# A change to a kernel

A Trainium2 kernel in Tile for eight cores. Each change is traced through the code before it is run; then its result is given, and at the end why.

## The inputs

From the reference program:

~~~python
D_MODEL = 2048
BATCH = 1
SEQ = 256
DEPTH = 1
CHUNK = 64
Q_BLOCK = 128
FOX_HEADS = 8
FOX_HEAD_DIM = 128
FOX_WIDTH = FOX_HEADS * FOX_HEAD_DIM
HG_HEADS = 8
HG_KEY_DIM = 128
HG_VAL_DIM = 128
HG_KW = HG_HEADS * HG_KEY_DIM
HG_VW = HG_HEADS * HG_VAL_DIM
PEER_HEADS = 8
PEER_NKEYS = 128
PEER_EXPERTS = PEER_NKEYS * PEER_NKEYS
PEER_DKEY = 256
PEER_HALF = PEER_DKEY // 2
PEER_TOPK = 16
PEER_TOK_BLOCK = 128
EPS = 1e-6
SPLIT_SIZES = (FOX_WIDTH, FOX_WIDTH, FOX_WIDTH, FOX_HEADS,
               HG_KW, HG_KW, HG_VW, HG_VW,
               D_MODEL, D_MODEL)
N_IN = sum(SPLIT_SIZES)
kernel_name = "fox_hgrn2_peer_gated_hybrid"
_drawn_inputs = setup_float32
def setup_float32(seed: int = 0) -> dict:
    key = jax.random.key(0)
    ks = jax.random.split(key, 16)
    f32 = jnp.float32
    nrm = lambda k, shape, s: (jax.random.normal(k, shape, f32) * s)
    return {
        "x": nrm(ks[0], (BATCH, SEQ, D_MODEL), 1.0),
        "norm1_g": 1.0 + nrm(ks[1], (DEPTH, D_MODEL), 0.02),
        "w_in": nrm(ks[2], (DEPTH, D_MODEL, N_IN), D_MODEL ** -0.5),
        "fox_f_bias": 2.0 + nrm(ks[3], (DEPTH, FOX_HEADS), 0.1),
        "hg_lb_logits": nrm(ks[4], (DEPTH + 1, HG_KW), 0.1),
        "hg_norm_g": 1.0 + nrm(ks[5], (DEPTH, HG_VW), 0.02),
        "w_a_up": nrm(ks[6], (DEPTH, FOX_WIDTH, D_MODEL), FOX_WIDTH ** -0.5),
        "w_b_up": nrm(ks[7], (DEPTH, HG_VW, D_MODEL), HG_VW ** -0.5),
        "w_o": nrm(ks[8], (DEPTH, D_MODEL, D_MODEL), D_MODEL ** -0.5),
        "norm2_g": 1.0 + nrm(ks[9], (DEPTH, D_MODEL), 0.02),
        "peer_wq": nrm(ks[10], (DEPTH, D_MODEL, PEER_HEADS * PEER_DKEY), D_MODEL ** -0.5),
        "peer_keys": nrm(ks[11], (DEPTH, PEER_HEADS, 2, PEER_NKEYS, PEER_HALF), PEER_HALF ** -0.5),
        "peer_u": nrm(ks[12], (DEPTH, PEER_EXPERTS, D_MODEL), D_MODEL ** -0.5),
        "peer_v": nrm(ks[13], (DEPTH, PEER_EXPERTS, D_MODEL), (PEER_HEADS * PEER_TOPK) ** -0.5),
        "norm_f_g": 1.0 + nrm(ks[14], (D_MODEL,), 0.02),
    }
def setup_float32(seed=0):
    import zlib
    import numpy as np
    out = dict(_drawn_inputs(seed))
    spreads = {}
    factors = {'norm1_g': 4.518,
     'fox_f_bias': 3.882,
     'hg_lb_logits': 8.0,
     'hg_norm_g': 21.357,
     'norm2_g': 64.0,
     'norm_f_g': 7.763}
    for name, (base, spread) in spreads.items():
        noise = np.random.default_rng([zlib.crc32(name.encode()), seed]).standard_normal(out[name].shape)
        drawn = base * np.exp(spread * noise) if base else spread * noise
        out[name] = __import__('jax').numpy.asarray(drawn.astype(out[name].dtype))
    for name, factor in factors.items():
        out[name] = (out[name] * factor).astype(out[name].dtype)
    return out
def setup_inputs():
    return {k: jnp.asarray(v).astype(jnp.bfloat16) for k, v in setup_float32(0).items()}
~~~

## The kernel

This version passes the check below. Parts that the changes do not touch are left out, as marked.

~~~python
from contextlib import ExitStack
import numpy as np
import ml_dtypes
import concourse.bass as bass
import concourse.tile as tile
from concourse import mybir
BF = mybir.dt.bfloat16
F32 = mybir.dt.float32
U8 = mybir.dt.uint8
U32 = mybir.dt.uint32
ALU = mybir.AluOpType
AF = mybir.ActivationFunctionType
AX = mybir.AxisListType
RG = [list(range(8))]
EPS = 1e-6
NEG = -1.0e30
S4, S8 = 24, 7
ALL = ("core_a", "core_b", "hbm")
def input_shard_spec():
    return {
        "hg_lb_logits": (None, ALL),
        "hg_norm_g": (None, ALL),
# ... lines 23 to 32 left out
def _tables():
    idx = np.arange(128)
    ident = np.eye(128)
    sel = np.zeros((128, 64))
    sel[idx, idx % 16] = 1
    sel[idx, 32 + 16 + idx % 16] = 1
    cm = np.where(idx[None] <= idx[:, None], 0.0, NEG)
    tri = (idx[:, None] <= idx[None]).astype(np.float32)
    cb = np.concatenate([ident, np.tile(idx[None], (128, 1)), cm, tri, sel], axis=1).astype(ml_dtypes.bfloat16)
# ... lines 42 to 49 left out
def kernel(tc, ins, outs):
    E = mybir.EngineType
    with tc.manual_schedule(engines={E.PE, E.Activation, E.DVE, E.SP, E.Pool}):
        _body(tc, ins, outs)
def _body(tc, ins, outs):
# ... lines 55 to 58 left out
    V, S, G, T = nc.vector, nc.scalar, nc.gpsimd, nc.tensor
    class Exchange:
        def __init__(self, dests):
            self.cm = tc.collective(replica_groups=RG, shared_outs=[d for d in dests], sems=len(dests))
            self.cc = self.cm.__enter__()
            self.n = 0
        def send(self, o, i, kind, pat, sizes=None):
            sem = self.cc.sems[self.n]
            self.n += 1
            inc = self.cc.remote_dma_broadcast_einops(o, i, remote_sem=sem, sizes=sizes, **{kind: pat})
            return sem, inc, o
        def wait(self, h):
            self.cc.wait_inc(h[0], h[1], acquire=[h[2]])
        def close(self):
            self.cm.__exit__(None, None, None)
    with ExitStack() as top:
        const = top.enter_context(tc.sbuf_pool(name="const", bufs=1))
        psum = top.enter_context(tc.psum_pool(name="psum", bufs=1))
        long = top.enter_context(tc.sbuf_pool(name="long", bufs=1))
        big = top.enter_context(tc.sbuf_pool(name="big", bufs=1))
        nbig = [0]
        def slot(shape, dt=BF, tag="s4", bufs=S4):
            nbig[0] += 1
            return big.tile(shape, dt, name=f"{tag}_{nbig[0]}", tag=tag, bufs=bufs)
        def s8(shape, dt=BF):
            return slot(shape, dt, "s8", S8)
        nps = [0]
        def ps(shape, dt=F32, tag="ps", bufs=6):
            nps[0] += 1
            return psum.tile(shape, dt, name=f"ps{nps[0]}", tag=tag, bufs=bufs)
        epa = ExitStack()
        pa = epa.enter_context(tc.sbuf_pool(name="pa", bufs=1, side="right"))
        cb = const.tile([128, 576], BF, name="cb")
        cu = pa.tile([128, 5, 128], U8, name="cu")
        ident, iota, cmask = (cb[:, i * 128 : i * 128 + 128] for i in range(3))
        sel = [cb[:, 512:544], cb[:, 544:576]]
        loads = []
        def ld(out, in_, win=0, after=None):
            h = nc.sync.dma_start(out=out, in_=in_)
            for name in ([loads[-win]] if win else []) + ([after.ins.name] if after is not None else []):
                tc.add_manual_dep(
                    h.ins, name,
                    mybir.DependencyInfo(mybir.DependencyClass.Sync, mybir.DependencyReason.DATA),
                    reason="bounds the loads in flight",
                )
            loads.append(h.ins.name)
# ... lines 105 to 108 left out
        g1n = pa.tile([16, 128], BF, name="g1n")
        S.dma_start(out=g1n[:], in_=ins["norm1_g"][0].rearrange("(k p) -> k p", p=128))
        ld(xn[:, 1, :], x0[128:256, :])
        lbl = pa.tile([128, 2], BF, name="lbl")
        S.dma_start(out=lbl[:], in_=ins["hg_lb_logits"][:, :].rearrange("l k -> k l"))
        fb = pa.tile([128, 1], BF, name="fb")
        S.dma_start(out=fb[:], in_=ins["fox_f_bias"][:, :].to_broadcast([128, 1]))
        pid = nc.sync.partition_id()
        w0 = ins["w_in"][0].rearrange("(k p) n -> p k n", p=128)
        W = {}
        def wload(name, off, stride, n, win=0):
            t = slot([128, 16, n]) if n == 128 else s8([128, 16, n])
            for h in range(1 if n < 256 else 2):
                ks = slice(0, 16) if n < 256 else slice(h * 8, h * 8 + 8)
                ld(t[:, ks, :], w0[:, ks, bass.ds(pid * stride + off, n)], win=win)
            W[name] = t
# ... lines 125 to 127 left out
        wfv = pa.tile([128, 16, 129], BF, name="w_fv")
# ... lines 129 to 134 left out
        gbc = pa.tile([128, 128], BF, name="gbc")
# ... lines 136 to 141 left out
        ld(wb[:], ins["w_b_up"][0].rearrange("(k p) n -> p k n", p=128), win=2)
        u0 = ins["peer_u"][0]
        v0 = ins["peer_v"][0]
        UN = {}
        PT = (1,)
        def uload(i, after=None):
            UN[i] = slot([128, 2048])
            u = u0[i * 128 : i * 128 + 128, :]
            if i not in PT:
                uv = u.rearrange("(m j) (a f) -> a j m f", m=4, a=4)
                for a in range(4):
                    ld(
                        UN[i][a * 32 : a * 32 + 32, :].rearrange("p (m f) -> p m f", m=4), uv[a],
                        win=0 if after is not None else 8, after=after if a == 0 else None,
                    )
            else:
                ld(UN[i][:], u, win=5 if i == 1 else 2, after=after)
        UT = {}
        def uhalf(i, g, act):
            if g == 0:
                UT[i] = slot([128, 16, 128])
            tp = ps([128, 8, 128], BF, tag="tr", bufs=2)
            un = UN[i][:].rearrange("p (q k) -> p k q", k=16)
            for k in range(8):
                T.transpose(tp[:, k, :], un[:, g * 8 + k], ident)
            if act:
                S.copy(UT[i][:, g * 8 : g * 8 + 8, :], tp[:])
            else:
                V.tensor_copy(UT[i][:, g * 8 : g * 8 + 8, :], tp[:])
        def ublocks(i):
            UT[i] = slot([128, 8, 128, 2])
            V.transpose(
                UT[i][:].rearrange("p k j s -> p (k j s)").bitcast(U32).rearrange("p (k m j) -> p m k j", k=8, m=4),
                UN[i][:].bitcast(U32).rearrange("p (m q k) -> p m k q", m=4, k=8),
            )
        def ut(i, k):
            return UT[i][:, k, :] if i in PT else UT[i][:, k // 2, :, k % 2]
        xo = long.tile([128, 2, 256], BF, name="xo")
        g2 = long.tile([128, 2], BF, name="g2")
        kn = long.tile([128, 2, 128], BF, name="kn")
        oaA = slot([128, 8, 256])
        obA = slot([128, 8, 256])
        mgA = [slot([128, 8, 256]) for _ in range(2)]
        hiA = [slot([128, 8, 256]) for _ in range(2)]
        ssA = long.tile([8, 256], F32, name="ssA")
        x1A = long.tile([128, 8, 64], BF, name="x1A")
        X1 = Exchange([oaA[:], obA[:], mgA[0][:], mgA[1][:], hiA[0][:], hiA[1][:], ssA[:], x1A[:]])
        neghalf = const.tile([128, 2], F32, name="neghalf")
        G.memset(neghalf[:], -0.5)
        onesf = const.tile([128, 128], F32, name="onesf")
        G.memset(onesf[:], 1.0)
        ones = const.tile([128, 1], BF, name="ones")
        G.memset(ones[:], 1.0)
        one_t = pa.tile([128, 256], F32, name="one_t")
        G.memset(one_t[:], 1.0)
        AT = pa.tile([128, 3, 128], BF, name="AT")
        G.memset(AT[:], 0.0)
        identf = const.tile([128, 128], F32, name="identf")
        G.tensor_copy(identf[:], ident)
        trif = pa.tile([128, 128], F32, name="trif")
        G.tensor_copy(trif[:], cb[:, 384:512])
        ident2 = const.tile([128, 128], BF, name="ident2")
        iota8 = const.tile([128, 128, 8], BF, name="iota8")
        S.preload_act_table_set("sigmoid_and_others")
        junk = slot([128, 2048])
        ss1 = pa.tile([128, 2], F32, name="ss1")
        for tt in range(2):
            S.activation(junk[:], xn[:, tt, :], AF.Square, accum_out=ss1[:, tt : tt + 1])
        g1p = ps([128, 16], BF)
        g1T = pa.tile([128, 16], F32, name="g1T")
        hT = s8([128, 16, 256])
        ms1 = pa.tile([128, 2], F32, name="ms1")
        rstd = pa.tile([128, 2], F32, name="rstd")
        for tt in range(2):
# ... lines 216 to 232 left out
        lbd = pa.tile([128, 1], F32, name="lbd")
        V.tensor_tensor(lbd[:], lbl[:, 0:1], lbl[:, 1:2], ALU.subtract)
        lb = pa.tile([128, 1], F32, name="lb")
        S.activation(lb[:], lbd[:], AF.Sigmoid)
        oml = pa.tile([128, 1], F32, name="oml")
        V.tensor_scalar(oml[:], lb[:], -1.0, 1.0, ALU.mult, ALU.add)
        noml = pa.tile([128, 1], F32, name="noml")
        V.tensor_scalar(noml[:], lb[:], 1.0, None, ALU.subtract)
        fbf = pa.tile([128, 1], F32, name="fbf")
        V.tensor_copy(fbf[:], fb[:])
        def z_cols(w, c0=0):
            p = ps([128, 256])
            for k in range(16):
                T.matmul(p[:], lhsT=w[:, k, c0 : c0 + 128], rhs=hT[:, k, :], start=k == 0, stop=k == 15)
            return p
        def z_rows(w, n):
            p = ps([128, 2, n])
            for tt in range(2):
                for k in range(16):
                    T.matmul(
                        p[:, tt, :], lhsT=hT[:, k, tt * 128 : tt * 128 + 128], rhs=w[:, k, :n],
                        start=k == 0, stop=k == 15,
                    )
            return p
        phf = ps([128, 256])
        rstdh = pa.tile([128, 2], F32, name="rstdh")
        dg = pa.tile([128, 2, 128], F32, name="dg")
# ... lines 260 to 268 left out
        rbc = pa.tile([128, 256], F32, name="rbc")
        V.tensor_copy(rbc[:], rbp[:])
        zhf = pa.tile([128, 256], F32, name="zhf")
        V.tensor_tensor(zhf[:], phf[:], rbc[:], ALU.mult)
        sgf = pa.tile([128, 256], F32, name="sgf")
# ... lines 274 to 276 left out
        fg = pa.tile([128, 256], F32, name="fg")
        V.tensor_scalar(fg[:], sgf[:], oml[:], lb[:], ALU.mult, ALU.add)
        kin = pa.tile([128, 256], F32, name="kin")
        V.tensor_scalar(kin[:], sgf[:], noml[:], oml[:], ALU.mult, ALU.add)
        p = z_cols(W["hq"])
        zhq = pa.tile([128, 256], F32, name="zhq")
        V.tensor_tensor(zhq[:], p[:], rbc[:], ALU.mult)
        sgq = pa.tile([128, 256], F32, name="sgq")
        S.activation(sgq[:], zhq[:], AF.Sigmoid)
        S.preload_act_table_set("natural_log_exp_and_others")
        logf = pa.tile([128, 256], F32, name="logf")
        S.activation(logf[:], fg[:], AF.Ln)
        b = pa.tile([128, 256], F32, name="b")
        V.tensor_tensor_scan(b[:], one_t[:], logf[:], 0.0, ALU.mult, ALU.add)
        th = {}
        def gate_z(nme, ct):
            if nme not in th:
                th[nme] = (
                    slot([128, 2, 256], F32, "s2", 4),
                    slot([128, 2, 256], F32, "s2", 4),
                )
            p = z_cols(W[nme], ct * 128)
            V.tensor_tensor(th[nme][0][:, ct, :], p[:], rbc[:], ALU.mult)
        def gate_t(nme, ct):
            z, t = th[nme]
            S.activation(t[:, ct, :], z[:, ct, :], AF.Tanh, scale=0.5)
# ... lines 303 to 305 left out
        zf = pa.tile([128, 2], F32, name="zf")
        V.tensor_tensor(zf[:], pfv[:, :, 128], rstd[:], ALU.mult)
        V.tensor_scalar(zf[:], zf[:], fbf[:], None, ALU.add)
        az = pa.tile([128, 2], F32, name="az")
# ... lines 310 to 312 left out
        zneg = pa.tile([128, 2], F32, name="zneg")
        V.tensor_scalar(zneg[:], zf[:], -1.0, 0.0, ALU.mult, ALU.max)
        qin = pa.tile([128, 256], F32, name="qin")
        G.tensor_tensor(qin[:], zhq[:], sgq[:], ALU.mult)
        G.tensor_copy(iota8[:], iota.unsqueeze(2).to_broadcast([128, 128, 8]))
        fv = pa.tile([128, 2, 128], BF, name="fv")
        for tt in range(2):
            S.activation(fv[:, tt, :], pfv[:, tt, 0:128], AF.Copy, scale=rstd[:, tt : tt + 1])
        nlf = pa.tile([128, 2], F32, name="nlf")
        nlb = pa.tile([128, 2, 128], F32, name="nlb")
        LV = (128, 64, 32, 16, 8)
        DE = s8([128, 7, 256], F32)
        EE = s8([128, 7, 256], F32)
        XX = slot([128, 7, 256])
        def blk(ap, h):
            return ap.rearrange("p (n s h) -> p n s h", s=2, h=h)
# ... lines 329 to 350 left out
        qT = pa.tile([128, 256], BF, name="qT")
# ... lines 352 to 359 left out
        kT = pa.tile([128, 256], BF, name="kT")
        V.scalar_tensor_tensor(kT[:], p[:], 128.0**-0.5, rbc[:], ALU.mult, ALU.mult)
        SP = ps([128, 384])
# ... lines 363 to 384 left out
        for tt in (1, 0):
            n = 128 * (tt + 1)
            nm = pa.tile([128, 1], F32, name=f"nm{tt}")
            V.tensor_reduce(nm[:], spv[tt], axis=AX.X, op=ALU.max, negate=True)
            pes[tt] = pa.tile([128, 256], F32, name=f"pe{tt}")
            lss[tt] = pa.tile([128, 1], F32, name=f"ls{tt}")
            S.activation(pes[tt][:, :n], spv[tt], AF.Exp, bias=nm[:], accum_out=lss[tt][:])
        def score(m):
            V.copy_predicated(AT[:, 0:2, :], cu[:, m, :].unsqueeze(1).to_broadcast([128, 2, 128]), pl0[:, 0:2, :] if m == 4 else pls[m // 2][:, m % 2])
        score(0)
        score(1)
        for tt in (1, 0):
            n = 128 * (tt + 1)
            rl = pa.tile([128, 1], F32, name=f"rl{tt}")
            V.reciprocal(rl[:], lss[tt][:])
            nms[tt] = pa.tile([128, 256], BF, name=f"pn{tt}")
# ... lines 401 to 403 left out
        pT = pa.tile([128, 3, 128], BF, name="pT")
        ptp = ps([128, 3, 128], BF, tag="tr", bufs=2)
        for tt in (1, 0):
            for kt in range(tt + 1):
                T.transpose(ptp[:, tt + kt, :], nms[tt][:, kt * 128 : kt * 128 + 128], ident)
        V.tensor_copy(pT[:], ptp[:])
        score(4)
        V.tensor_copy(AT[:, 2, :], pl0[:, 2, :])
        hv = pa.tile([128, 2, 128], BF, name="hv")
        for tt in range(2):
            V.tensor_scalar(hv[:, tt, :], phi[:, tt, :], rstd[:, tt : tt + 1], None, ALU.mult)
        def z_hg(tt):
            p = ps([128, 128])
            for k in range(16):
                T.matmul(
                    p[:], lhsT=hT[:, k, tt * 128 : tt * 128 + 128], rhs=W["hg"][:, k, :],
                    start=k == 0, stop=k == 15,
                )
            return p
# ... lines 423 to 427 left out
        oa = pa.tile([128, 256], BF, name="oa")
# ... lines 429 to 431 left out
        thg = pa.tile([128, 2, 128], F32, name="thg")
        zg = pa.tile([128, 2, 128], F32, name="zg")
        gs = pa.tile([128, 2, 128], F32, name="gs")
        for tt in range(2):
# ... lines 436 to 441 left out
        sso = pa.tile([128, 2], F32, name="sso")
        for tt in range(2):
            S.activation(junk[:, :128], po[:, tt, :], AF.Square, accum_out=sso[:, tt : tt + 1])
        V.tensor_scalar(sso[:], sso[:], 1.0 / 128, EPS, ALU.mult, ALU.add)
        ro = pa.tile([128, 2], F32, name="ro")
        G.tensor_tensor(ro[:], sso[:], neghalf[:], ALU.pow)
        ob = pa.tile([128, 2, 128], BF, name="ob")
        obp = ps([128, 256], BF, tag="tr", bufs=2)
        for tt in range(2):
            V.scalar_tensor_tensor(gs[:, tt, :], thg[:, tt, :], 1.0, zg[:, tt, :], ALU.add, ALU.mult)
            V.scalar_tensor_tensor(ob[:, tt, :], po[:, tt, :], ro[:, tt : tt + 1], gs[:, tt, :], ALU.mult, ALU.mult)
        gate_t("ga", 0)
# ... lines 454 to 456 left out
        for tt in range(2):
            T.transpose(obp[:, tt * 128 : tt * 128 + 128], ob[:, tt, :], ident)
        obT = pa.tile([128, 256], BF, name="obT")
# ... lines 460 to 469 left out
        gate_t("gb", 1)
        X1.wait(h_oa)
        X1.wait(h_ob)
        def up(w, oA, ct):
            p = ps([128, 256])
            for r in range(8):
                T.matmul(
                    p[:], lhsT=w[:, r, ct * 128 : ct * 128 + 128], rhs=oA[:, r, :],
                    start=r == 0, stop=r == 7,
                )
            return p
        h_mg, m1 = [], []
        for ct in range(2):
            m1.append(pa.tile([128, 256], F32, name=f"m1{ct}"))
            p = up(wa, oaA, ct)
            V.scalar_tensor_tensor(m1[ct][:], th["ga"][1][:, ct, :], 1.0, p[:], ALU.add, ALU.mult)
        for ct in range(2):
            m2 = pa.tile([128, 256], F32, name=f"m2{ct}")
            p = up(wb, obA, ct)
            V.scalar_tensor_tensor(m2[:], th["gb"][1][:, ct, :], 1.0, p[:], ALU.add, ALU.mult)
            mg = pa.tile([128, 256], BF, name=f"mg{ct}")
# ... lines 491 to 496 left out
        for h in h_mg:
            X1.wait(h)
        g2h = long.tile([128, 2], F32, name="g2h")
        V.tensor_scalar(g2h[:], g2[:], 0.5, None, ALU.mult)
        wq = s8([128, 16, 256])
        wqv = ins["peer_wq"][0].rearrange("(p k) n -> p k n", k=16)
        for h in range(2):
            ld(wq[h * 64 : h * 64 + 64], wqv[h * 64 : h * 64 + 64], after=mg_done if h == 0 else None)
        pb = top.enter_context(tc.sbuf_pool(name="pb", bufs=1, side="right", reuse_waits="tile"))
        x1s = pb.tile([128, 8, 64], BF, name="x1s")
        sq = pb.tile([128, 2, 256], BF, name="sq")
        px, h_hi = [ps([128, 256]) for _ in range(2)], []
        def residual(dt):
            for tt in range(2):
                T.matmul(
                    px[dt][:, tt * 128 : tt * 128 + 128], lhsT=xo[:, tt, dt:256:2], rhs=ident2[:],
                    start=False, stop=False,
                )
        def wo_part(dt, ct):
            for r in range(8):
                T.matmul(
                    px[dt][:], lhsT=wo[:, ct * 8 + r, dt:256:2], rhs=mgA[ct][:, r, :],
                    start=ct == 0 and r == 0, stop=ct == 1 and r == 7,
                )
        def x1_out(dt):
            hi = pb.tile([128, 256], BF, name=f"hi{dt}")
            hi_done = V.tensor_scalar(hi[:], px[dt][:], g2h[:, dt : dt + 1], None, ALU.mult)
            S.activation(sq[:, dt, :], px[dt][:], AF.Square, scale=0.5)
            h_hi.append(X1.send(hiA[dt][:], hi[:], "repeat", "R (i k) f -> S (R i) k f", {"k": 8}))
            V.tensor_scalar(
                x1s[:].rearrange("p s (d t r) -> p d t s r", d=2, t=2)[:, dt],
                px[dt][:].rearrange("p (t s r) -> p t s r", t=2, s=8),
                0.5, None, ALU.mult,
            )
            return hi_done
# ... lines 532 to 544 left out
        ssr = pb.tile([1, 256], F32, name="ssr")
# ... lines 546 to 548 left out
        for h in (*h_hi, h_ss, h_x1):
            X1.wait(h)
        X1.close()
        kTk = long.tile([128, 2, 128], BF, name="kTk")
# ... lines 553 to 556 left out
        qh = pb.tile([128, 2, 256], BF, name="qh")
        ql = pb.tile([128, 2, 256], BF, name="ql")
# ... lines 559 to 573 left out
        gf = pb.tile([32, 2048], BF, name="gf")
        ld(gf[:], ins["norm_f_g"][None, :].to_broadcast([32, 2048]))
        Vt = {}
        def vload(i, h):
            if h == 0:
                Vt[i] = slot([128, 2048])
            c = slice(h * 1024, h * 1024 + 1024)
            ld(Vt[i][:, c], v0[i * 128 : i * 128 + 128, c], win=3)
        for i in range(3):
            vload(i, 0)
        rt = pb.tile([128, 96], BF, name="rt")
        GR = s8([128, 2, 8, 256])
        Gr = [GR[:, t] for t in range(2)]
        FO = s8([128, 2, 2048])
        rcv = [pb.tile([128, 2, 512], BF, name=f"rcv{dc}") for dc in range(3)]
        rl0 = pb.tile([128, 512], BF, name="rl0")
        rl1 = [pb.tile([128, 256], BF, name=f"rl1{h}") for h in range(2)]
        rfA = pb.tile([128, 2, 1], F32, name="rfA")
        X2 = Exchange(
            [rt[:], Gr[0], Gr[1]]
            + [rcv[dc][:].rearrange("p a b -> p (a b)") for dc in range(3)]
            + [rl0[:], rl1[0][:], rl1[1][:]]
            + [FO[:, :, c : c + 256] for c in range(0, 2048, 256)]
            + [rfA[:]]
        )
        r2tp = ps([128, 2])
        for tt in range(2):
            T.matmul(r2tp[:, tt : tt + 1], lhsT=ssA[:, tt * 128 : tt * 128 + 128], rhs=onesf[:8, 0:1], start=True, stop=True)
        r2t = pb.tile([128, 2], F32, name="r2t")
# ... lines 603 to 605 left out
        for tt in range(2):
# ... lines 607 to 612 left out
        d2 = pb.tile([128, 2, 128], F32, name="d2")
        for tt in range(2):
            G.tensor_scalar(d2[:, tt, :], identf[:], r2t[:, tt : tt + 1], None, ALU.mult)
        r2b = pb.tile([128, 256], F32, name="r2b")
        rsrc = pb.tile([16, 8, 96], BF, name="rsrc")
        R = [dict() for _ in range(2)]
        def rt_tile(name, shape, dt=F32):
            for tt in range(2):
                R[tt][name] = pb.tile(shape, dt, name=f"{name}{tt}")
        rt_tile("sc", [128, 2, 128])
        rt_tile("mx", [128, 2, 16])
        rt_tile("mi", [128, 2, 16], U32)
        rt_tile("s2", [128, 2, 128])
        rt_tile("mif", [128, 2, 16], BF)
        rt_tile("cand", [128, 16, 16])
        rt_tile("bv", [128, 16])
        rt_tile("pos", [128, 16], U32)
        rt_tile("cd2", [128, 256])
        rt_tile("ab", [128, 2, 16], U32)
        rt_tile("abf", [128, 2, 16], BF)
        rt_tile("nm", [128, 1])
        rt_tile("ge", [128, 16])
# ... lines 635 to 638 left out
        def route():
# ... lines 640 to 674 left out
            def places(c, e):
                for tt in range(2):
                    e.tensor_tensor(
                        R[tt][f"oh{c}"][:],
                        iota[:, :16].unsqueeze(1).to_broadcast([128, 16, 16]),
                        R[tt]["abf"][:, c, :].unsqueeze(2).to_broadcast([128, 16, 16]),
                        ALU.is_equal,
                    )
            def picked(c, tt, e):
                oh = R[tt][f"oh{c}"]
                e.tensor_tensor(oh[:], oh[:], R[tt]["mif"][:, c, :].unsqueeze(1).to_broadcast([128, 16, 16]), ALU.mult)
            def indices(c, tt):
                with nc.allow_low_precision(reason="integers up to 127"):
                    V.tensor_reduce(R[tt]["pk"][:, c, :], R[tt][f"oh{c}"][:], axis=AX.X, op=ALU.add)
# ... lines 689 to 712 left out
            for tt in range(2):
# ... lines 714 to 719 left out
                )
            X2.wait(X2.send(rt[:], rsrc[:], "rearrange", "R p S f -> S (R p) f"))
            yield
            OJ = s8([128, 4, 128, 8])
            OI = s8([128, 4, 128, 8])
            Gs = s8([128, 2, 8, 256])
            def bc(j, q):
                return rt[:, j * 32 + q * 8 : j * 32 + q * 8 + 8].unsqueeze(1).to_broadcast([128, 128, 8])
            def onehot(t, j, q):
                V.tensor_tensor(t[:, q], iota8[:], bc(j, q), ALU.is_equal)
            def weigh(q, e):
                e.tensor_tensor(OI[:, q], OI[:, q], bc(2, q), ALU.mult)
            def gates(h):
                gsv = Gs[:, h].rearrange("p s (i r) -> p r s i", r=16)
                for g in range(4):
                    gp = ps([128, 4, 128])
                    for j in range(4):
                        t = h * 16 + g * 4 + j
                        T.matmul(
                            gp[:, j, :], lhsT=OJ[:, t // 8, :, t % 8], rhs=OI[:, t // 8, :, t % 8],
                            start=True, stop=True,
                        )
                    S.copy(gsv[:, g * 4 : g * 4 + 4].rearrange("p t s i -> p t (s i)"), gp[:])
                X2.wait(X2.send(Gr[h], Gs[:, h], "rearrange", "R p S f -> S p R f"))
            for q in range(2):
                onehot(OJ, 1, q)
                onehot(OI, 0, q)
                weigh(q, V)
            yield
            gates(0)
            yield
            onehot(OI, 0, 2)
            weigh(2, G)
# ... lines 753 to 756 left out
            yield
            onehot(OJ, 1, 3)
            yield
            gates(1)
            yield
        steps = route()
        H = s8([128, 16, 256])
        hz = {}
        def hid(i, ks):
            i2, ii = divmod(i, 2)
            if i not in hz:
                hz[i] = hz[i - 1] if ii else ps([128, 2, 256])
            p = hz[i]
            for k in ks:
                T.matmul(
                    p[:, ii, :], lhsT=ut(i, k), rhs=hiA[k % 2][:, k // 2, :],
                    start=k == 0, stop=k == 15,
                )
        zs = {}
        def hid_scale(i2):
            zs[i2] = slot([128, 2, 256], F32, "s2", 4)
            r2v = r2b[:].unsqueeze(1).to_broadcast([128, 2, 256])
            if i2 < 6:
                S.copy(zs[i2][:], hz[i2 * 2][:])
                G.tensor_tensor(zs[i2][:], zs[i2][:], r2v, ALU.mult)
            else:
                V.tensor_tensor(zs[i2][:], hz[i2 * 2][:], r2v, ALU.mult)
        def hid_act(i2):
            S.activation(H[:, i2 * 2 : i2 * 2 + 2, :], zs[i2][:], AF.Gelu_apprx_tanh)
        A = s8([128, 16, 256])
        hv5 = H[:].rearrange("p i (t q r) -> p t i q r", t=2, q=8)
        av5 = A[:].rearrange("p i (t q r) -> p t i q r", t=2, q=8)
        def gate(t, i0, n):
            isl = slice(i0, i0 + n)
            grv = Gr[t].rearrange("p q (i r) -> p i q r", r=16)
            V.tensor_tensor(av5[:, t, isl], hv5[:, t, isl], grv[:, isl], ALU.mult)
        def step():
            next(steps, None)
        mid = {9: [None], 13: [None]}
        plan = {
            0: [2, 3, None, 4, 5], 1: [None, 6], 2: [7], 3: [None, 8, 9, None], 9: [10, 11, 12, 13], 10: [None, 14],
            13: [15, None], 14: [None, None], 15: [None],
        }
        def run_plan(qs):
            for q in qs:
                if q is None:
                    step()
                else:
                    ublocks(q)
        step()
        for i in range(16):
            if i + 1 in PT:
                uhalf(i + 1, 0, True)
            hid(i, range(8))
# ... lines 811 to 834 left out
            if i == 14:
                gate(0, 8, 4)
        hid_act(7)
        for _ in steps:
            pass
        gate(0, 12, 2)
        gate(0, 14, 2)
        gate(1, 0, 4)
        gate(1, 4, 4)
        gate(1, 8, 4)
        gate(1, 12, 4)
        ssf = pb.tile([32, 8], F32, name="ssf")
        fj = pb.tile([32, 256], BF, name="fj")
        rf = pb.tile([32, 1], F32, name="rf")
        def resid(dc):
            pp = [ps([32, 256]) for _ in range(2)]
            for h in range(2):
                for dt in range(2):
                    T.matmul(
                        pp[h][:].rearrange("p (c d) -> p d c", d=2)[:, dt],
                        lhsT=x1A[:, dc * 2 + h, dt * 32 : dt * 32 + 32], rhs=ident, start=dt == 0, stop=False,
                    )
            return pp
        def vpart(tt, c0, n):
            p = ps([128, n])
            for i in range(16):
                T.matmul(
                    p[:], lhsT=A[:, i, tt * 128 : tt * 128 + 128], rhs=Vt[i][:, c0 : c0 + n],
                    start=i == 0, stop=i == 15,
                )
            return p
        def total(pp, h, tt, src):
            T.matmul(pp[h][:], lhsT=sel[tt], rhs=src, start=False, stop=tt == 1)
        def norm_out(pp, dc, hs):
            fins = {h: slot([32, 256], BF, "fin", 4) for h in hs}
            def square(h):
                S.activation(fj[:], pp[h][:], AF.Square, accum_out=ssf[:, dc * 2 + h : dc * 2 + h + 1])
            def scale(h):
                V.tensor_tensor(fins[h][:], pp[h][:], gf[:, dc * 512 + h * 256 : dc * 512 + h * 256 + 256], ALU.mult)
            if len(hs) == 2:
                square(0)
                scale(1)
                square(1)
                scale(0)
            else:
                square(hs[0])
                scale(hs[0])
            for h in hs:
                c = dc * 512 + h * 256
                done.append(
                    X2.send(FO[:, :, c : c + 256], fins[h][:], "repeat", "R (t p) f -> S (R p) t f", {"t": 2})
                )
        def a2a(dst, src):
            X2.wait(X2.send(dst, src, "rearrange", "R (S p) f -> S (R p) f"))
        done = []
        def finish(dc):
            pp = resid(dc)
            for h in range(2):
                for t2 in range(2):
                    total(pp, h, t2, rcv[dc][:, t2, h * 256 : h * 256 + 256])
            norm_out(pp, dc, (0, 1))
        snd = [slot([128, 2, 512], BF, "s2", 4) for _ in range(3)]
        for tt, dc in ((0, 0), (0, 1), (1, 0), (1, 1), (0, 2), (1, 2)):
            p = vpart(tt, dc * 512, 512)
            if tt == 0:
                V.tensor_copy(snd[dc][:, tt, :], p[:])
            else:
                S.copy(snd[dc][:, tt, :], p[:])
                a2a(rcv[dc][:].rearrange("p a b -> p (a b)"), snd[dc][:].rearrange("p a b -> p (a b)"))
            if dc == 2:
                finish(tt)
        s0 = slot([128, 2, 512], BF, "s2", 4)
        p = vpart(0, 1536, 512)
        V.tensor_copy(s0[:, 0, :], p[:])
        finish(2)
        a2a(rl0[:], s0[:, 0, :])
        pp = resid(3)
        p = vpart(1, 1536, 256)
        V.tensor_copy(s0[:, 1, 0:256], p[:])
        a2a(rl1[0][:], s0[:, 1, 0:256])
        p = vpart(1, 1792, 256)
        V.tensor_copy(s0[:, 1, 256:512], p[:])
        a2a(rl1[1][:], s0[:, 1, 256:512])
        for h in range(2):
            total(pp, h, 0, rl0[:, h * 256 : h * 256 + 256])
        for h in range(2):
            total(pp, h, 1, rl1[h][:])
            norm_out(pp, 3, (h,))
        V.tensor_reduce(rf[:], ssf[:], axis=AX.X, op=ALU.add)
        V.tensor_scalar(rf[:], rf[:], 1.0 / 2048, EPS, ALU.mult, ALU.add)
        G.tensor_tensor(rf[:], rf[:], neghalf[:32, :1], ALU.pow)
        done.append(X2.send(rfA[:], rf[:], "repeat", "R (t p) f -> S (R p) t f", {"t": 2}))
        for h in done:
            X2.wait(h)
        X2.close()
        ov = outs[0][0].rearrange("(t p) d -> p t d", p=128)
        OO = s8([128, 2, 2048])
        for tt in range(2):
            for h in range(2):
                c = slice(h * 1024, h * 1024 + 1024)
                if tt + h < 2:
                    V.tensor_scalar(OO[:, tt, c], FO[:, tt, c], rfA[:, tt, :], None, ALU.mult)
                else:
                    S.activation(OO[:, tt, c], FO[:, tt, c], AF.Copy, scale=rfA[:, tt, :])
                nc.sync.dma_start(out=ov[:, tt, c], in_=OO[:, tt, c])
~~~

## The check

Each version is built for the chip and then run in the instruction-level simulator with its race detector on. The run must end, and the outputs must be finite and agree with the reference within bounds. A version can fail by a data race, a semaphore race, a deadlock, NaN or inf, wrong values, a read of memory that it has not written, or a refusal by the build. The simulator fills memory that was never written with NaN and refuses most reads of bytes that still belong to an earlier tile. Tile gives a tile its slot at its first write; tiles of one tag take their slots in the order in which the code first writes them, while other ready work may be reordered; a deadlock over slots is found when the kernel is built.

## Change 1, to the kernel above

~~~diff
--- before.py
+++ after.py
@@ -58,13 +58,15 @@
     cu_d = nc.inline_tensor(cu_np, name="tab_cu")
     V, S, G, T = nc.vector, nc.scalar, nc.gpsimd, nc.tensor
     class Exchange:
-        def __init__(self, dests):
-            self.cm = tc.collective(replica_groups=RG, shared_outs=[d for d in dests], sems=len(dests))
+        def __init__(self, dests, sems):
+            self.cm = tc.collective(replica_groups=RG, shared_outs=dests, sems=sems)
             self.cc = self.cm.__enter__()
             self.n = 0
-        def send(self, o, i, kind, pat, sizes=None):
-            sem = self.cc.sems[self.n]
+        def sem(self):
             self.n += 1
+            return self.cc.sems[self.n - 1]
+        def send(self, o, i, kind, pat, sizes=None, sem=None):
+            sem = sem or self.sem()
             inc = self.cc.remote_dma_broadcast_einops(o, i, remote_sem=sem, sizes=sizes, **{kind: pat})
             return sem, inc, o
         def wait(self, h):
@@ -73,7 +75,8 @@
             self.cm.__exit__(None, None, None)
     with ExitStack() as top:
         const = top.enter_context(tc.sbuf_pool(name="const", bufs=1))
-        psum = top.enter_context(tc.psum_pool(name="psum", bufs=1))
+        eps_ = ExitStack()
+        psum = eps_.enter_context(tc.psum_pool(name="psum", bufs=1))
         long = top.enter_context(tc.sbuf_pool(name="long", bufs=1))
         big = top.enter_context(tc.sbuf_pool(name="big", bufs=1))
         nbig = [0]
@@ -83,7 +86,7 @@
         def s8(shape, dt=BF):
             return slot(shape, dt, "s8", S8)
         nps = [0]
-        def ps(shape, dt=F32, tag="ps", bufs=6):
+        def ps(shape, dt=F32, tag="ps", bufs=8):
             nps[0] += 1
             return psum.tile(shape, dt, name=f"ps{nps[0]}", tag=tag, bufs=bufs)
         epa = ExitStack()
@@ -143,7 +146,7 @@
         u0 = ins["peer_u"][0]
         v0 = ins["peer_v"][0]
         UN = {}
-        PT = (1,)
+        PT = ()
         def uload(i, after=None):
             UN[i] = slot([128, 2048])
             u = u0[i * 128 : i * 128 + 128, :]
@@ -160,7 +163,7 @@
         def uhalf(i, g, act):
             if g == 0:
                 UT[i] = slot([128, 16, 128])
-            tp = ps([128, 8, 128], BF, tag="tr", bufs=2)
+            tp = ps([128, 8, 128], BF)
             un = UN[i][:].rearrange("p (q k) -> p k q", k=16)
             for k in range(8):
                 T.transpose(tp[:, k, :], un[:, g * 8 + k], ident)
@@ -185,7 +188,7 @@
         hiA = [slot([128, 8, 256]) for _ in range(2)]
         ssA = long.tile([8, 256], F32, name="ssA")
         x1A = long.tile([128, 8, 64], BF, name="x1A")
-        X1 = Exchange([oaA[:], obA[:], mgA[0][:], mgA[1][:], hiA[0][:], hiA[1][:], ssA[:], x1A[:]])
+        X1 = Exchange([oaA[:], obA[:], mgA[0][:], mgA[1][:], hiA[0][:], hiA[1][:], ssA[:], x1A[:]], 8)
         neghalf = const.tile([128, 2], F32, name="neghalf")
         G.memset(neghalf[:], -0.5)
         onesf = const.tile([128, 128], F32, name="onesf")
@@ -402,7 +405,7 @@
         score(2)
         score(3)
         pT = pa.tile([128, 3, 128], BF, name="pT")
-        ptp = ps([128, 3, 128], BF, tag="tr", bufs=2)
+        ptp = ps([128, 3, 128], BF)
         for tt in (1, 0):
             for kt in range(tt + 1):
                 T.transpose(ptp[:, tt + kt, :], nms[tt][:, kt * 128 : kt * 128 + 128], ident)
@@ -446,7 +449,7 @@
         ro = pa.tile([128, 2], F32, name="ro")
         G.tensor_tensor(ro[:], sso[:], neghalf[:], ALU.pow)
         ob = pa.tile([128, 2, 128], BF, name="ob")
-        obp = ps([128, 256], BF, tag="tr", bufs=2)
+        obp = ps([128, 256], BF)
         for tt in range(2):
             V.scalar_tensor_tensor(gs[:, tt, :], thg[:, tt, :], 1.0, zg[:, tt, :], ALU.add, ALU.mult)
             V.scalar_tensor_tensor(ob[:, tt, :], po[:, tt, :], ro[:, tt : tt + 1], gs[:, tt, :], ALU.mult, ALU.mult)
@@ -571,8 +574,8 @@
             V.tensor_tensor(ql[:, c, :], pq[c][:], qh[:, c, :], ALU.subtract)
         for i in range(8, 16):
             uload(i)
-        gf = pb.tile([32, 2048], BF, name="gf")
-        ld(gf[:], ins["norm_f_g"][None, :].to_broadcast([32, 2048]))
+        gf = pb.tile([32, 2050], BF, name="gf")
+        ld(gf[:, :2048], ins["norm_f_g"][None, :].to_broadcast([32, 2048]))
         Vt = {}
         def vload(i, h):
             if h == 0:
@@ -584,18 +587,10 @@
         rt = pb.tile([128, 96], BF, name="rt")
         GR = s8([128, 2, 8, 256])
         Gr = [GR[:, t] for t in range(2)]
-        FO = s8([128, 2, 2048])
-        rcv = [pb.tile([128, 2, 512], BF, name=f"rcv{dc}") for dc in range(3)]
-        rl0 = pb.tile([128, 512], BF, name="rl0")
-        rl1 = [pb.tile([128, 256], BF, name=f"rl1{h}") for h in range(2)]
-        rfA = pb.tile([128, 2, 1], F32, name="rfA")
-        X2 = Exchange(
-            [rt[:], Gr[0], Gr[1]]
-            + [rcv[dc][:].rearrange("p a b -> p (a b)") for dc in range(3)]
-            + [rl0[:], rl1[0][:], rl1[1][:]]
-            + [FO[:, :, c : c + 256] for c in range(0, 2048, 256)]
-            + [rfA[:]]
-        )
+        FO = s8([128, 2, 2050])
+        PIECES = [(t, dc, 512) for t in range(2) for dc in range(4)][:-1] + [(1, 3, 256), (1, 4, 256)]
+        rcv = {(t, dc): pb.tile([128, n], BF, name=f"rcv{t}{dc}") for t, dc, n in PIECES}
+        X2 = Exchange([rt[:], Gr[0], Gr[1]] + [r[:] for r in rcv.values()] + [FO[:, t, :] for t in range(2)], 14)
         r2tp = ps([128, 2])
         for tt in range(2):
             T.matmul(r2tp[:, tt : tt + 1], lhsT=ssA[:, tt * 128 : tt * 128 + 128], rhs=onesf[:8, 0:1], start=True, stop=True)
@@ -732,7 +727,7 @@
             def gates(h):
                 gsv = Gs[:, h].rearrange("p s (i r) -> p r s i", r=16)
                 for g in range(4):
-                    gp = ps([128, 4, 128])
+                    gp = ps([128, 4, 128], tag="v" if h else "ps", bufs=3 if h else 8)
                     for j in range(4):
                         t = h * 16 + g * 4 + j
                         T.matmul(
@@ -740,13 +735,13 @@
                             start=True, stop=True,
                         )
                     S.copy(gsv[:, g * 4 : g * 4 + 4].rearrange("p t s i -> p t (s i)"), gp[:])
-                X2.wait(X2.send(Gr[h], Gs[:, h], "rearrange", "R p S f -> S p R f"))
+                return X2.send(Gr[h], Gs[:, h], "rearrange", "R p S f -> S p R f")
             for q in range(2):
                 onehot(OJ, 1, q)
                 onehot(OI, 0, q)
                 weigh(q, V)
             yield
-            gates(0)
+            X2.wait(gates(0))
             yield
             onehot(OI, 0, 2)
             weigh(2, G)
@@ -754,10 +749,11 @@
             onehot(OI, 0, 3)
             weigh(3, G)
             onehot(OJ, 1, 2)
-            yield
             onehot(OJ, 1, 3)
             yield
-            gates(1)
+            h = gates(1)
+            yield
+            X2.wait(h)
             yield
         steps = route()
         H = s8([128, 16, 256])
@@ -794,8 +790,8 @@
             next(steps, None)
         mid = {9: [None], 13: [None]}
         plan = {
-            0: [2, 3, None, 4, 5], 1: [None, 6], 2: [7], 3: [None, 8, 9, None], 9: [10, 11, 12, 13], 10: [None, 14],
-            13: [15, None], 14: [None, None], 15: [None],
+            0: [2, 3, None, 4, 5], 1: [None, 6], 2: [7], 3: [None, 8, 9, None, 10], 9: [11, 12, 13], 10: [None, 14],
+            13: [15, None],
         }
         def run_plan(qs):
             for q in qs:
@@ -803,6 +799,7 @@
                     step()
                 else:
                     ublocks(q)
+        ublocks(1)
         step()
         for i in range(16):
             if i + 1 in PT:
@@ -835,105 +832,122 @@
             if i == 14:
                 gate(0, 8, 4)
         hid_act(7)
-        for _ in steps:
-            pass
+        S.preload_act_table_set("sqrt_and_others")
         gate(0, 12, 2)
         gate(0, 14, 2)
-        gate(1, 0, 4)
-        gate(1, 4, 4)
-        gate(1, 8, 4)
-        gate(1, 12, 4)
-        ssf = pb.tile([32, 8], F32, name="ssf")
-        fj = pb.tile([32, 256], BF, name="fj")
-        rf = pb.tile([32, 1], F32, name="rf")
-        def resid(dc):
-            pp = [ps([32, 256]) for _ in range(2)]
-            for h in range(2):
+        eps_.close()
+        psum = top.enter_context(tc.psum_pool(name="psumv", bufs=1))
+        ssf = pb.tile([32, 2, 5], F32, name="ssf")
+        fj = pb.tile([32, 512], BF, name="fj")
+        rest = pb.tile([32, 2], F32, name="rest")
+        std = pb.tile([32, 2], F32, name="std")
+        fo_sem = [X2.sem() for _ in range(2)]
+        fo_inc = [0, 0]
+        SUM = {}
+        def width(dc):
+            return 512 if dc < 3 else 256
+        def col(dc):
+            return dc * 512 if dc < 4 else 1792
+        def resid(dst, dc):
+            c0 = col(dc) // 256
+            for h in range(width(dc) // 256):
                 for dt in range(2):
                     T.matmul(
-                        pp[h][:].rearrange("p (c d) -> p d c", d=2)[:, dt],
-                        lhsT=x1A[:, dc * 2 + h, dt * 32 : dt * 32 + 32], rhs=ident, start=dt == 0, stop=False,
+                        dst[:, h * 256 : h * 256 + 256].rearrange("p (c d) -> p d c", d=2)[:, dt],
+                        lhsT=x1A[:, c0 + h, dt * 32 : dt * 32 + 32], rhs=ident, start=h + dt == 0, stop=False,
                     )
-            return pp
+        def summed(dc):
+            if dc not in SUM:
+                SUM[dc] = ps([32, width(dc)], tag="sum" if dc < 3 else "sum2", bufs=3 if dc < 3 else 2)
+                resid(SUM[dc], dc)
+            return SUM[dc]
         def vpart(tt, c0, n):
-            p = ps([128, n])
+            p = ps([128, 512], tag="v", bufs=3)
             for i in range(16):
                 T.matmul(
-                    p[:], lhsT=A[:, i, tt * 128 : tt * 128 + 128], rhs=Vt[i][:, c0 : c0 + n],
+                    p[:, :n], lhsT=A[:, i, tt * 128 : tt * 128 + 128], rhs=Vt[i][:, c0 : c0 + n],
                     start=i == 0, stop=i == 15,
                 )
             return p
-        def total(pp, h, tt, src):
-            T.matmul(pp[h][:], lhsT=sel[tt], rhs=src, start=False, stop=tt == 1)
-        def norm_out(pp, dc, hs):
-            fins = {h: slot([32, 256], BF, "fin", 4) for h in hs}
-            def square(h):
-                S.activation(fj[:], pp[h][:], AF.Square, accum_out=ssf[:, dc * 2 + h : dc * 2 + h + 1])
-            def scale(h):
-                V.tensor_tensor(fins[h][:], pp[h][:], gf[:, dc * 512 + h * 256 : dc * 512 + h * 256 + 256], ALU.mult)
-            if len(hs) == 2:
-                square(0)
-                scale(1)
-                square(1)
-                scale(0)
-            else:
-                square(hs[0])
-                scale(hs[0])
-            for h in hs:
-                c = dc * 512 + h * 256
-                done.append(
-                    X2.send(FO[:, :, c : c + 256], fins[h][:], "repeat", "R (t p) f -> S (R p) t f", {"t": 2})
-                )
-        def a2a(dst, src):
-            X2.wait(X2.send(dst, src, "rearrange", "R (S p) f -> S (R p) f"))
-        done = []
-        def finish(dc):
-            pp = resid(dc)
-            for h in range(2):
-                for t2 in range(2):
-                    total(pp, h, t2, rcv[dc][:, t2, h * 256 : h * 256 + 256])
-            norm_out(pp, dc, (0, 1))
-        snd = [slot([128, 2, 512], BF, "s2", 4) for _ in range(3)]
-        for tt, dc in ((0, 0), (0, 1), (1, 0), (1, 1), (0, 2), (1, 2)):
-            p = vpart(tt, dc * 512, 512)
-            if tt == 0:
-                V.tensor_copy(snd[dc][:, tt, :], p[:])
-            else:
-                S.copy(snd[dc][:, tt, :], p[:])
-                a2a(rcv[dc][:].rearrange("p a b -> p (a b)"), snd[dc][:].rearrange("p a b -> p (a b)"))
-            if dc == 2:
-                finish(tt)
-        s0 = slot([128, 2, 512], BF, "s2", 4)
-        p = vpart(0, 1536, 512)
-        V.tensor_copy(s0[:, 0, :], p[:])
-        finish(2)
-        a2a(rl0[:], s0[:, 0, :])
-        pp = resid(3)
-        p = vpart(1, 1536, 256)
-        V.tensor_copy(s0[:, 1, 0:256], p[:])
-        a2a(rl1[0][:], s0[:, 1, 0:256])
-        p = vpart(1, 1792, 256)
-        V.tensor_copy(s0[:, 1, 256:512], p[:])
-        a2a(rl1[1][:], s0[:, 1, 256:512])
-        for h in range(2):
-            total(pp, h, 0, rl0[:, h * 256 : h * 256 + 256])
-        for h in range(2):
-            total(pp, h, 1, rl1[h][:])
-            norm_out(pp, 3, (h,))
-        V.tensor_reduce(rf[:], ssf[:], axis=AX.X, op=ALU.add)
-        V.tensor_scalar(rf[:], rf[:], 1.0 / 2048, EPS, ALU.mult, ALU.add)
-        G.tensor_tensor(rf[:], rf[:], neghalf[:32, :1], ALU.pow)
-        done.append(X2.send(rfA[:], rf[:], "repeat", "R (t p) f -> S (R p) t f", {"t": 2}))
-        for h in done:
-            X2.wait(h)
-        X2.close()
+        def vout(tt, dc, n):
+            p = vpart(tt, col(dc), n)
+            t = slot([128, 2, 512], BF, "s2", 4)[:, 0, :n]
+            S.copy(t, p[:, :n])
+            return X2.send(rcv[tt, dc][:], t, "rearrange", "R (S p) f -> S (R p) f")
+        def finish(tt, dc, src, second=None):
+            n = width(dc)
+            pp = summed(dc)
+            if second is not None:
+                T.matmul(second[:, :n], lhsT=sel[tt], rhs=src, start=False, stop=True)
+            T.matmul(pp[:], lhsT=sel[tt], rhs=src, start=False, stop=True)
+            rows = slice(tt * 16, tt * 16 + 16)
+            fin = slot([32, 514], BF, "fin", 3)
+            last = dc == 4
+            S.activation(fj[:, :n], pp[:], AF.Square, accum_out=ssf[:, tt, dc : dc + 1])
+            V.tensor_tensor(
+                fin[:, :n], (pp if second is None else second)[:, :n], gf[:, col(dc) : col(dc) + n], ALU.mult
+            )
+            if last:
+                S.activation(
+                    std[:, tt : tt + 1], ssf[:, tt, 4:5], AF.Sqrt, bias=rest[:, tt : tt + 1], scale=1.0 / 2048
+                )
+                V.reciprocal(fin[:, n : n + 2].bitcast(F32), std[:, tt : tt + 1])
+                n += 2
+            if dc == 3:
+                V.tensor_reduce(rest[:, tt : tt + 1], ssf[:, tt, 0:4], axis=AX.X, op=ALU.add)
+                V.tensor_scalar(rest[:, tt : tt + 1], rest[:, tt : tt + 1], 1.0 / 2048, EPS, ALU.mult, ALU.add)
+            fo_inc[tt] += X2.send(
+                FO[:, tt, col(dc) : col(dc) + n], fin[rows, :n], "repeat", "R p f -> S (R p) f", sem=fo_sem[tt]
+            )[1]
         ov = outs[0][0].rearrange("(t p) d -> p t d", p=128)
         OO = s8([128, 2, 2048])
-        for tt in range(2):
-            for h in range(2):
-                c = slice(h * 1024, h * 1024 + 1024)
-                if tt + h < 2:
-                    V.tensor_scalar(OO[:, tt, c], FO[:, tt, c], rfA[:, tt, :], None, ALU.mult)
+        def out(tt):
+            rf = FO[:, tt, 2048:2050].bitcast(F32)
+            for k, (c0, c1) in enumerate(((0, 512), (512, 1280), (1280, 2048))):
+                if k < 2:
+                    V.tensor_scalar(OO[:, tt, c0:c1], FO[:, tt, c0:c1], rf, None, ALU.mult)
                 else:
-                    S.activation(OO[:, tt, c], FO[:, tt, c], AF.Copy, scale=rfA[:, tt, :])
-                nc.sync.dma_start(out=ov[:, tt, c], in_=OO[:, tt, c])
+                    S.activation(OO[:, tt, c0:c1], FO[:, tt, c0:c1], AF.Copy, scale=rf)
+                nc.sync.dma_start(out=ov[:, tt, c0:c1], in_=OO[:, tt, c0:c1])
+        def arrived(tt):
+            X2.wait((fo_sem[tt], fo_inc[tt], FO[:, tt, :]))
+        step()
+        h = vout(0, 0, 512)
+        step()
+        X2.wait(h)
+        step()
+        h = vout(0, 1, 512)
+        for g in range(4):
+            gate(1, g * 4, 4)
+        finish(0, 0, rcv[0, 0][:])
+        X2.wait(h)
+        h = vout(0, 2, 512)
+        finish(0, 1, rcv[0, 1][:])
+        X2.wait(h)
+        h = vout(0, 3, 512)
+        finish(0, 2, rcv[0, 2][:])
+        X2.wait(h)
+        h = vout(1, 0, 512)
+        finish(0, 3, rcv[0, 3][:, 0:256])
+        finish(0, 4, rcv[0, 3][:, 256:512])
+        X2.wait(h)
+        h = vout(1, 1, 512)
+        finish(1, 0, rcv[1, 0][:])
+        arrived(0)
+        X2.wait(h)
+        h = vout(1, 2, 512)
+        finish(1, 1, rcv[1, 1][:])
+        X2.wait(h)
+        out(0)
+        h = vout(1, 3, 256)
+        finish(1, 2, rcv[1, 2][:])
+        X2.wait(h)
+        second = ps([128, 512], tag="v", bufs=3)[:32]
+        resid(second, 4)
+        h = vout(1, 4, 256)
+        finish(1, 3, rcv[1, 3][:])
+        X2.wait(h)
+        finish(1, 4, rcv[1, 4][:], second)
+        arrived(1)
+        X2.close()
+        out(1)
~~~

### Trace

1. Hunks in diff order.
   - Exchange takes a `sems` count, gains `sem()`, and `send` accepts a given semaphore.
   - The PSUM pool moves to `eps_`. Tag "ps" goes from 6 to 8 bufs, and tag "tr" (2 bufs) disappears from `uhalf`, `ptp` and `obp`.
   - `PT` becomes empty.
   - X1 is given 8 semaphores.
   - `gf` and `FO` widen to 2050 columns. `rcv` becomes nine tiles. X2 gets 14 semaphores.
   - `gates` uses tag "v" for h=1 and returns its handle. One yield is removed and one added in `route`.
   - `plan` moves `ublocks(10)` to i=3 and drops the last Nones. `ublocks(1)` runs before the first step.
   - The tail is rewritten: new pool "psumv", per-half `finish`, Sqrt and reciprocal in place of pow, and `out(tt)`.

2. Semaphore count. X1 sends oa, ob, two mg, two hi, ss and x1, which is 8. X2 takes rt, gates(0), two `fo_sem`, gates(1), and `vout` four times for tt=0 and five for tt=1: 1+1+2+1+9 = 14. The last index is 13, so the list is exactly used.

3. Can a wait on `fo_sem[tt]` be met by the wrong increments? Five sends per tt go to one semaphore, and `fo_inc[tt] +=` sums the returned counts. The only wait is `arrived(tt)`, on the whole sum. The Trainium skill's DMA page warns that a partial value of a shared semaphore says nothing about which bytes landed. Here no partial value is awaited: arrived(0) follows finish(0,4), and arrived(1) follows finish(1,4). The full sum needs every send from all ranks.

4. PSUM capacity. The old pool has tag "ps" × 8 = 8 banks. If `gates(1)` ran before `eps_.close()`, tag "v" would add 3 banks and reach 11. When does it run? Steps in the loop: initial 1, i=0 one, i=1 one, i=3 two, mid 9 one, i=10 one, mid 13 one, i=13 one, giving 9. Three more follow after the close. `route` is partly left out. With n unseen yields before the rt send, and a yield assumed on the single unprinted line before `onehot(OI, 0, 3)`, `gates(1)` is resumption n+6 and its wait n+7. With n=4 or 5 these are 10/11 or 11/12, after the close and within 12 steps. The printed order, three steps around vout(0,0), fits this. `ps` reads `psum` as a closure variable that `_body` rebinds, so tag "v" then comes from psumv. The unseen yields stay a risk.

5. psumv holds v 3 + sum 3 + sum2 2 = 8 banks. SUM[0..2] take "sum", SUM[3..4] "sum2", each kept from tt=0 to tt=1. Late in the run "v" holds `second`, then vout(1,4), with the vout(1,3) tile released by its S.copy. That is at most three, with no cycle.

6. Merging "tr" into "ps". Formerly at most 6 + 2 tiles were live, now 8 in one tag. `ptp` and `obp` add two entries to the order and two slots are added. A span that fitted 6 fits 8.

7. Written-bits in `resid`. For width 512: h=0, dt=0 has start=True and clears the bank on the first quadrant. The other three matmuls write disjoint columns with clear bits, so they overwrite. `finish(0,dc)` adds with start=False, stop=True; `finish(1,dc)` adds again with start=False. Does the earlier stop end the accumulation? The Trainium skill's PSUM page says last_mm has no observable effect on hardware. The bits remain set, and no other start touches these banks.

8. Rows. sel[0] has ones in columns 0-15, sel[1] in 16-31. After tt=0, rows 0-15 are complete and rows 16-31 hold only the residual; `rows` sends just 0:16. After tt=1 rows 16-31 have residual plus tt1 sums, and 16:32 is sent. The extra rows are finite, so Sqrt and reciprocal see positive values. The square for tt=1 is stored separately in `ssf[:, tt, dc]`.

9. `second` for (1,4): resid(second,4) uses c0 = 1792//256 = 7 and width 256. It gets sel[1] on the same source. It lacks the tt=0 sum, which touches only rows 0-15, and those are not sent. ACT reads `pp` and DVE reads `second`, in different banks. Elsewhere both read `pp`; a printed wait is absent, but same-bank pairs of engines within a tensor are serialized.

10. Norm. dc=3 reduces ssf 0:4 into `rest`, scaled by 1/2048 plus EPS. dc=4 gives std = sqrt(ssf4/2048 + rest), then the reciprocal. `rest` is written before dc=4 for each tt. This equals the old pow(-0.5) within bf16 needs.

11. Packed scale. `fin[:, 256:258].bitcast(F32)` starts at byte 512. FO columns 2048:2050 start at byte 4096 for tt=0 and 4100+4096 = 8196 for tt=1, both multiples of 4. The send copies 258 columns to FO[:, tt, 1792:2050], and both sides have the same dtype. Could a bf16 half look like NaN on the way? Low halves may carry such a pattern, but a plain DMA moves bytes, and `out` reads the pair only as F32. A finite check on DMA data would be the only exposure. `out` reads columns 0:2048 as bf16, all covered: three pieces of 512, then 1536:1792 and 1792:2048.

12. Pieces. `PIECES[:-1]` drops (1,3,512), then adds two of 256: nine tiles. vout(0,3) at 512 fills rcv[0,3], split 0:256 and 256:512 for dc 3 and 4. vout(1,3) and vout(1,4) write their own tiles at columns 1536 and 1792. Each is waited before its `finish`.

13. A and gate order. vout(0,0) and vout(0,1) read A columns 0:128, made by gate(0,...). gate(1,...) follows the third step, after the gates(1) wait under step 4, and precedes vout(1,0). Disjoint token halves give no conflict.

14. Slots. s8 has GR, FO, OJ, OI, Gs, H, A = 7; OO first writes in out(0), after gates(1) has finished with OJ and OI, so a slot frees. s2 has four slots for nine vout tiles, each send awaited within about one piece. "fin" has three slots, freed by sends that depend on nothing later. s4 with UT[10] early: UN 10-15 is 6, UT 4-9 is 6, UT[10], two hiA, plus Vt. Up to nine Vt fit in 24; the in-loop loads are partly left out.

15. UT[1]. `uload(1)` now takes the four-piece layout, matching `ublocks` and the `ut` branch for i not in PT; ublocks(1) precedes the first `hid`. `uload` and `ut` follow `PT`, and `ublocks(1)` is called by hand to match, so the layout is consistent.

16. Space. rcv totals 7·1024 + 2·512 = 8192 bytes, as before. "fin" goes from 2048 to 3084, `fj` adds 512, and s8 adds 8 bytes or padding × 7. The growth is near 2 KiB; the total cannot be formed.

17. Weighing. No certain fault was met. The riskiest new access is the tag "v" allocation of gates(1), which needs `eps_.close()` first; the three trailing `step()` calls place it there. Next is the FO read in `out(0)` during open sends, closed by `arrived(0)` on the full sum. Residual doubt is on space and unseen yields. The forecast is a pass.

Verdict before the run: it passes the check (chance of passing: 77 in 100).

### Result

The version produced NaN or inf.

~~~text
concourse.bass_interp.WorkerFailure: Worker process crashed during simulation: 1 (exit code 1)
Worker 1 raised bass_rust.NonfiniteError: fin_102_1692 has 1 nan elements, 0.02422480620155039%
~~~

## Trying a fix

Step 11 named this exposure. 1/4128 is 0.0242248%, and 4128 = 16 × 258, the last `fin[rows, :n]`: on worker 1 one half of a packed F32 reads as a bf16 NaN. Repair: send the scale as two genuine bf16 terms and add them on arrival.

~~~diff
--- before.py
+++ after.py
@@ -892,5 +892,7 @@
                     std[:, tt : tt + 1], ssf[:, tt, 4:5], AF.Sqrt, bias=rest[:, tt : tt + 1], scale=1.0 / 2048
                 )
-                V.reciprocal(fin[:, n : n + 2].bitcast(F32), std[:, tt : tt + 1])
+                V.reciprocal(std[:, tt : tt + 1], std[:, tt : tt + 1])
+                V.tensor_copy(fin[:, n : n + 1], std[:, tt : tt + 1])
+                V.tensor_tensor(fin[:, n + 1 : n + 2], std[:, tt : tt + 1], fin[:, n : n + 1], ALU.subtract)
                 n += 2
             if dc == 3:
@@ -903,5 +905,6 @@
         OO = s8([128, 2, 2048])
         def out(tt):
-            rf = FO[:, tt, 2048:2050].bitcast(F32)
+            rf = r2t[:, tt : tt + 1]
+            V.tensor_tensor(rf, FO[:, tt, 2048:2049], FO[:, tt, 2049:2050], ALU.add)
             for k, (c0, c1) in enumerate(((0, 512), (512, 1280), (1280, 2048))):
                 if k < 2:
~~~

Both sent columns are now finite bf16 numbers: the rounded reciprocal and its remainder. Their sum keeps about 16 significant bits, ample for a bf16 output. The 258-column send, its semaphore and its count stay. `r2t` is F32 with one column per token half and is reused after its routing work, so no space is added. The remaining risk is a fault in the second half's tail, such as a race or wrong values, that the crash may have hidden. Chance of passing: 84 in 100.

The patched version stopped with an error in the simulator.

~~~text
concourse.bass_interp.WorkerFailure: Worker process crashed during simulation: 2 (exit code 1), 3 (exit code 1), 4 (exit code 1), 5 (exit code 1)
Worker 2 raised RuntimeError: I-1721: start=False matmul into ps62_1585 outside an open accumulation group in that PSUM bank (none started, already stopped, or the data belongs to another group): missing start=True?
(The other workers' errors are in this exception's `raised`, and on stderr.)
~~~

### A second try, on top of the first

The NaN is gone; the run now gets further and shows a fault that it hid. The message blames a `start=False` matmul into `ps62_1585`. `summed` allocates a sum tile and calls `resid` only once, and `finish(0, dc)` ends that group with `stop=True`. `finish(1, dc)` then adds to the same tile with `start=False`: the group is already stopped. A rough count from 1585 past the `vout` and `finish` calls puts I-1721 at `finish(1, 0)` on `SUM[0]`. Step 7 judged this only by the chip's bits. All five sums share the slip; `second` has its own opening and is sound. A repair can open a group for each half. Running `resid` in every `summed` call does so without any read inside an open group, which `stop=False` would need.

~~~diff
--- before.py
+++ after.py
@@ -860,5 +860,5 @@
             if dc not in SUM:
                 SUM[dc] = ps([32, width(dc)], tag="sum" if dc < 3 else "sum2", bufs=3 if dc < 3 else 2)
-                resid(SUM[dc], dc)
+            resid(SUM[dc], dc)
             return SUM[dc]
         def vpart(tt, c0, n):
~~~

For each half, `resid` starts with `start=True` and overwrites all 32 rows, waiting for the first half's ACT and DVE reads. `sel[1]` then adds to rows 16-31, the only ones sent; rows 0-15 hold the finite residual. Tiles, banks and semaphores are unchanged, and the same sequence has already run for the first half. What remains open is the part no run has reached: the second half's packed sends, the two `arrived` waits and `out`. Chance of passing: 85 in 100.

The patched version passed the check.

The run confirms the two patches together within the check; the patched version was not run on a chip. Each half now has its own group, and the scale crosses as two true bf16 terms, so neither check is only quieted. Given up is one residual shared by both halves: 16 more matmuls, over `SUM[0]` to `SUM[4]`. That `finish(1, 0)` raised the second message is an inference from name suffixes; no run tested the second patch alone. That `r2t` has no later use that the first patch disturbs rests in part on left-out lines; the run that passed agrees with it.

## Why change 1 failed

The source of a send like this one is tested for finiteness in the dtype of the view through which it is read, here bf16, because the send reads `fin[rows, :n]` without a bitcast; the rule agrees with the first message and with the runs. Mantissa bits 14 to 7 of a low half are all ones in about 1 of 256, and the eight cores send 8·32 = 256 low halves, so a hit is likely. Before the change `rf` went into `rfA`, both F32, in a send of its own.

The second rule is stated by the second message: in the simulator, a matmul with `start=False` in this kernel needs a group that is open in its bank. Before the change, `total` closed a group only with `stop=tt == 1`, after both halves were added and before `norm_out` read it.

On a chip only the checker objects to the packed pair: the Trainium skill's DMA page names copy as memcpy and a cast only where source and destination dtypes differ, and `out` read the pair only through `bitcast(F32)` (not run).

The trace in hindsight. Step 11 went wrong. It asked "Could a bf16 half look like NaN on the way?", named the exposure, and dropped it because a copy moves bytes. That settles the chip, not the simulator, and the check given lists NaN as a failure. The tile's declaration, the F32 write into it and the send were all printed.

Step 7 asked "Does the earlier stop end the accumulation?" and again answered for the chip's bits alone. The simulator also follows whether a group is open. The printed `stop=True` in every `finish` and the single `resid` per sum tile were enough to raise the doubt.

Step 13 holds: `X2.wait` only declares a count, but later accesses to the acquired buffer wait for it, so the reads of `Gr[1]` by `gate(1, ...)` are ordered. Step 14 gives "each send awaited within about one piece" as the reason that the s2 slots suffice. That reason fails, because the wait covers the receive buffer and does not by itself free an s2 source slot. Step 4 rests on an assumed yield count; the error came during simulation, so the build had accepted the PSUM pools. Step 17 called the tag "v" allocation the riskiest access; the packed send and the reopened sum tiles were riskier.

To carry over. When a change packs an fp32 value into a bf16 tile, check the dtype under which each later instruction, a DMA send included, reads those bytes, and count how many low halves could show an all-ones bf16 exponent to the simulator. When a change reads a PSUM sum and adds to it later, check that each matmul with `start=False` still meets an open group.
